# A change to a kernel

A Trainium2 kernel in Tile. Each change is traced through the code before it is run; then its result is given, and at the end why.

## The inputs

From the reference program:

~~~python
D_MODEL = 1024
BATCH = 1
SEQ = 1024
DEPTH = 2
MIX_WIDTH = 2 * D_MODEL
HEAD_DIM = 64
BLOCK = 128
SWA_HEADS = (MIX_WIDTH // 4) // HEAD_DIM
SWA_KV_HEADS = SWA_HEADS // 4
SWA_WINDOW = 128
FOX_HEADS = (MIX_WIDTH // 4) // HEAD_DIM
SSM_HEAD_DIM = 64
SSM_HEADS = (MIX_WIDTH // 2) // SSM_HEAD_DIM
SSM_GROUPS = 2
SSM_STATE = 128
SSM_CONV = 4
SSM_CHUNK = 128
MEM_TOKENS = 256
MEM_HEADS = 4
MEM_HEAD_DIM = D_MODEL // MEM_HEADS
ROPE_THETA = 10000.0
EPS = 1e-6
NEG_INF = -1e30
SWA_W = SWA_HEADS * HEAD_DIM
SWA_KV_W = SWA_KV_HEADS * HEAD_DIM
FOX_W = FOX_HEADS * HEAD_DIM
SSM_W = SSM_HEADS * SSM_HEAD_DIM
SSM_BC_W = SSM_GROUPS * SSM_STATE
SSM_CONV_W = SSM_W + 2 * SSM_BC_W
IN_SPLITS = (SWA_W, SWA_KV_W, SWA_KV_W, SWA_W,
             FOX_W, FOX_W, FOX_W, FOX_HEADS, FOX_W,
             SSM_W, SSM_CONV_W, SSM_HEADS)
IN_W = SWA_W + 2 * SWA_KV_W + SWA_W + 4 * FOX_W + FOX_HEADS + SSM_W + SSM_CONV_W + SSM_HEADS
_drawn_inputs = setup_inputs
def setup_inputs(seed: int = 0) -> dict:
    key = jax.random.key(seed)
    ks = jax.random.split(key, 20)
    f32 = jnp.float32
    def nrm(k, shape, scale):
        return jax.random.normal(k, shape, f32) * scale
    dt0 = jnp.exp(jax.random.uniform(ks[7], (DEPTH, SSM_HEADS), f32, np.log(1e-3), np.log(1e-1)))
    return {
        "x": nrm(ks[0], (BATCH, SEQ, D_MODEL), 1.0),
        "mem": nrm(ks[1], (BATCH, MEM_TOKENS, D_MODEL), 1.0),
        "norm_mix_w": 1.0 + nrm(ks[2], (DEPTH, D_MODEL), 0.02),
        "w_in": nrm(ks[3], (DEPTH, D_MODEL, IN_W), D_MODEL ** -0.5),
        "b_forget": jax.random.uniform(ks[4], (DEPTH, FOX_HEADS), f32, 1.0, 6.0),
        "swa_sinks": nrm(ks[5], (DEPTH, SWA_HEADS), 0.5),
        "conv_w": nrm(ks[6], (DEPTH, SSM_CONV, SSM_CONV_W), SSM_CONV ** -0.5),
        "conv_b": nrm(ks[8], (DEPTH, SSM_CONV_W), 0.02),
        "dt_bias": dt0 + jnp.log(-jnp.expm1(-dt0)),
        "a_log": jnp.log(jax.random.uniform(ks[9], (DEPTH, SSM_HEADS), f32, 1.0, 16.0)),
        "d_skip": 1.0 + nrm(ks[10], (DEPTH, SSM_HEADS), 0.1),
        "ssm_norm_w": 1.0 + nrm(ks[11], (DEPTH, SSM_W), 0.02),
        "w_out": nrm(ks[12], (DEPTH, MIX_WIDTH, D_MODEL), MIX_WIDTH ** -0.5),
        "norm_xq_w": 1.0 + nrm(ks[13], (DEPTH, D_MODEL), 0.02),
        "norm_mem_w": 1.0 + nrm(ks[14], (DEPTH, D_MODEL), 0.02),
        "w_mq": nrm(ks[15], (DEPTH, D_MODEL, D_MODEL), D_MODEL ** -0.5),
        "w_mk": nrm(ks[16], (DEPTH, D_MODEL, D_MODEL), D_MODEL ** -0.5),
        "w_mv": nrm(ks[17], (DEPTH, D_MODEL, D_MODEL), D_MODEL ** -0.5),
        "w_mo": nrm(ks[18], (DEPTH, D_MODEL, D_MODEL), D_MODEL ** -0.5),
        "final_norm_w": 1.0 + nrm(ks[19], (D_MODEL,), 0.02),
    }
def setup_inputs(seed=0):
    import zlib
    import numpy as np
    out = dict(_drawn_inputs(seed))
    spreads = {}
    factors = {'swa_sinks': 8.0,
     'ssm_norm_w': 3.573,
     'norm_xq_w': 8.0,
     'norm_mem_w': 8.0,
     'final_norm_w': 2.837}
    for name, (base, spread) in spreads.items():
        noise = np.random.default_rng([zlib.crc32(name.encode()), seed]).standard_normal(out[name].shape)
        drawn = base * np.exp(spread * noise) if base else spread * noise
        out[name] = __import__('jax').numpy.asarray(drawn.astype(out[name].dtype))
    for name, factor in factors.items():
        out[name] = (out[name] * factor).astype(out[name].dtype)
    return out
~~~

## The kernel

This version passes the check below. Parts that the changes do not touch are left out, as marked.

~~~python
from contextlib import ExitStack
from itertools import chain
import numpy as np
import concourse.bass as bass
from concourse import mybir
F32 = mybir.dt.float32
F32R = mybir.dt.float32r
BF16 = mybir.dt.bfloat16
AF = mybir.ActivationFunctionType
ALU = mybir.AluOpType
AX = mybir.AxisListType
PSUM = bass.MemoryType.PSUM
P = 128
D = 1024
T = 1024
L = 2
KT = D // P
NB = T // P
HALF = 512
# ... lines 20 to 25 stand in the diff
LAST = (3, 0)
PIECES = (344, 320, 342, 342, 340)
O_V, O_Z = 24, 664
def f(ap):
    return ap.bitcast(F32)
class Net:
    def __init__(self, ctx, tc, a, out):
# ... lines 33 to 36 left out
        self.ready, self.ratio, self.clock = set(), 1.0, 0.0
        self.alt = 0
        self.nb, self.ntp = 3, 2
    def psum(self):
        return self.tc.tile_pool(name=self.nm("pq"), bufs=1, reuse_waits="tile", space=PSUM)
    def pool(self, name, bufs=2, side=None):
        kw = {} if side is None else {"side": side}
        return self.tc.tile_pool(name=name, bufs=bufs, reuse_waits="tile", **kw)
    def nm(self, s):
        self.n += 1
        return f"{s}_{self.n}"
    def tile(self, pool, shape, dt, tag, bufs=None):
        kw = {} if bufs is None else {"bufs": bufs}
        return pool.tile(shape, dt, tag=tag, name=self.nm(tag), **kw)
    def dma(self, dst, src):
        if dst.dtype == F32R:
            dst, src = f(dst), f(src)
        self.nc.sync.dma_start(dst, src)
    def hi(self, out, in_, scale=None):
        if scale is None:
            self.nc.scalar.copy(out, in_)
        else:
            self.nc.scalar.activation(out, in_, AF.Copy, bias=0.0, scale=scale)
    def lo(self, out, in_, hi, scale=None, eng=None):
        if scale is not None:
# ... lines 62 to 67 stand in the diff
            wp, tag, n = (self.wp, "w", 5) if pool is None else (pool, "x", 3)
            st = self.tile(wp, [P, 512], F32, tag + "st", 3)
            self.dma(st, src[:, s * 512 : (s + 1) * 512])
            if first is not None and s == 0:
                self.dma(first, self.a["memT"][:, 0:2, :])
            hi = self.tile(wp, [P, 512], F32R, tag + "hi", n)
            lo = self.tile(wp, [P, 512], F32R, tag + "lo", n)
            self.hi(hi, st)
            self.lo(lo, st, hi, eng=self.nc.vector if self.alt_w and s or first is not None else self.nc.gpsimd)
            parts.append((hi, lo))
        return parts
    def mm3(self, ps, ahi, alo, bhi, blo, first, last):
        mm = self.nc.tensor.matmul
        mm(ps, ahi, bhi, start=first, stop=False)
        mm(ps, alo, bhi, start=False, stop=False)
        mm(ps, ahi, blo, start=False, stop=last)
    def acc(self):
        return self.tile(self.pp, [P, HALF], F32, "acc", 2)
    def ps(self, tag, bufs=1, n=HALF):
        return self.tile(self.pq, [P, n], F32, tag, bufs)
# ... lines 88 to 97 left out
    def persistent(self):
        tc, ctx = self.tc, self.ctx
        self.pp = ctx.enter_context(tc.tile_pool(name="pp", bufs=2, space=PSUM))
        self.cp = ctx.enter_context(tc.tile_pool(name="cp", bufs=1))
        self.wp = ctx.enter_context(tc.tile_pool(name="wp", bufs=5))
        self.hp = ctx.enter_context(tc.tile_pool(name="hp", bufs=1))
        dr = ctx.enter_context(tc.tile_pool(name="dr", bufs=1, space=bass.MemoryType.DRAM))
        def dram(name, shape, dt=F32):
            return self.tile(dr, shape, dt, name)
# ... lines 107 to 109 left out
        self.vD = dram("v_st", [10, P, NB, P], F32R)
        self.zD = dram("z_st", [NB, P, D])
        self.gD = dram("g_st", [8, P, T])
        self.xsD = dram("xs_st", [NB, P, D + 256])
# ... lines 114 to 116 left out
        self.srD = dram("sr_st", [NB, 4, 32, 512], F32R)
        self.oner = dram("ones_st", [2, T], F32R)
        self.xD = dram("x_st", [KT, P, T])
        self.kDs = [[dram(f"mk{l}_{s}", [P, KT, MT], F32R) for s in ("hi", "lo")] for l in range(L)]
        self.mvDs = [[dram(f"mv{l}_{s}", [P, 2, D], F32R) for s in ("hi", "lo")] for l in range(L)]
    def constants(self):
        nc = self.nc
        self.ones = self.const("ones", [P, P])
        nc.vector.memset(self.ones, 1.0)
        self.onecol = self.const("onecol", [P, 1])
        nc.vector.memset(self.onecol, 1.0 / D)
        self.mhalf = self.const("mhalf", [P, 4])
        nc.scalar.activation(self.mhalf, self.ones[:, :4], AF.Copy, bias=0.0, scale=-0.5)
        self.ident = self.const("ident", [P, P])
    def const(self, name, shape, dt=F32):
        return self.tile(self.cp, shape, dt, name)
    def setup(self):
# ... lines 134 to 146 stand in the diff
        self.cdec = const("cdec", [P, NB, 16])
        with self.pool("su", 1) as pool:
            nmask = self.tile(pool, [P, P], F32, "nmask")
            self.dma(nmask, a["nmask"])
            nc.vector.tensor_copy(self.nmaskb, nmask)
    def fixed_rows(self):
        nc, a = self.nc, self.a
        with self.pool("fr", 1) as pool:
# ... lines 155 to 164 left out
            for c in range(NB):
                self.dma(self.srD[c].rearrange("b r t -> (b r) t"), zero[:, :512])
            for b in range(4):
                self.dma(self.slD[b, 0:2, :], oner)
                self.dma(self.srD[:, b, 2:10, :].rearrange("c r t -> r c t"), indr[:, None, :].to_broadcast([8, NB, 512]))
# ... lines 170 to 178 left out
    def spread(self, pool, ps, nch, rr):
        nc = self.nc
        with self.tc.high_priority(100):
# ... lines 182 to 186 left out
            B3 = [P, nch, P]
            nc.vector.tensor_tensor(
                out=dg[:, :nch], in0=self.ident[:, None, :].to_broadcast(B3),
                in1=rs[:, :nch, None].to_broadcast(B3), op=ALU.mult,
            )
        self.rs = rs
        yield (self.clock + 5.0,)
        n = nch * P
        pb = self.tp()
        nc.tensor.matmul(pb[:, :n], self.ones, dg[:, :nch].rearrange("p c d -> p (c d)"), start=True, stop=True)
# ... lines 197 to 207 left out
    def normed(self, pool, x, wcol, rr, n, hi, lo):
# ... lines 209 to 213 left out
        self.lo(lo, t[:, :n], hi, eng=nc.gpsimd if self.alt else nc.vector)
    def norm_half(self, pool, xs, accs, w, half):
        yield (self.clock + 3.0,)
        rr = yield from self.rstd(pool, accs, HALF)
        c = slice(half * HALF, (half + 1) * HALF)
        for k in range(KT):
            self.normed(pool, xs[k], w[:, k : k + 1], rr, HALF, self.hhi[:, k, c], self.hlo[:, k, c])
    def load_w(self, pool, src, n, tag):
        t = self.tile(pool, [P, n], F32, tag, 1)
        self.dma(t, src)
        return t
# ... lines 225 to 259 left out
    def proj_half(self, ws, half):
        return (yield from self.proj(ws, slice(half * HALF, (half + 1) * HALF), HALF))
    def proj(self, ws, c, n):
        ps = self.acc()[:, :n]
        for k in range(KT):
            whi, wlo = ws[k // 4]
            s = slice((k % 4) * P, (k % 4 + 1) * P)
            self.mm3(ps, whi[:, s], wlo[:, s], self.hhi[:, k, c], self.hlo[:, k, c], k == 0, k == KT - 1)
            yield 0.64 * n / HALF
        return ps
    def tokmaj(self, l, pools, first, norm):
        nc = self.nc
        mm = nc.tensor.matmul
        W = max(PIECES)
        with self.pool("tm", 2, side="right") as pool:
            self.fdt = self.tile(pool, [P, NB, 24], F32, "fdt", 1)
            ws = {}
            def load(pc):
                n = PIECES[pc]
                hi = self.tile(pool, [P, KT, W], F32R, "tmh")
                lo = self.tile(pool, [P, KT, W], F32R, "tml")
                src = self.a[f"w_tm{pc}"][l]
                for k in range(0, KT, 2):
                    st = self.tile(pool, [P, 2, W], F32, "tms", 3)
                    self.dma(st[:, :, :n], src[:, k : k + 2, :])
                    o = hi[:, k : k + 2, :n]
                    self.hi(o, st[:, :, :n])
                    self.lo(lo[:, k : k + 2, :n], st[:, :, :n], o, eng=nc.gpsimd)
                ws[pc] = (hi, lo)
            def run(pc, c):
                n = PIECES[pc]
                hi, lo = ws[pc]
                ps = self.acc() if c % 2 else self.big()
                cs = slice(c * P, (c + 1) * P)
                for k in range(KT):
                    mm(ps[:, :n], self.hhi[:, k, cs], hi[:, k, :n], start=k == 0, stop=False)
                    mm(ps[:, :n], self.hhi[:, k, cs], lo[:, k, :n], start=False, stop=False)
                    mm(ps[:, :n], self.hlo[:, k, cs], hi[:, k, :n], start=False, stop=k == KT - 1)
                    yield n / 800
                if pc < 2:
# ... lines 300 to 303 left out
                    self.lo(vt[:, :, 1, :], src5, vt[:, :, 0, :])
# ... lines 305 to 310 left out
                else:
                    z0 = sum(PIECES[:pc]) - O_Z
                    zt = self.tile(pool, [P, W], F32, "zt")
                    nc.scalar.activation(zt[:, :n], ps[:, :n], AF.Tanh, scale=0.5)
                    nc.vector.scalar_tensor_tensor(zt[:, :n], zt[:, :n], 1.0, ps[:, :n], ALU.add, ALU.mult)
                    self.dma(self.zD[c, :, z0 : z0 + n], zt[:, :n])
# ... lines 317 to 320 left out
            def gate_z():
                for pc in range(2, len(PIECES)):
                    load(pc)
                    for c in range(NB):
# ... lines 325 to 328 left out
            self.ratio, self.nb, self.alt_w = 0.0, 1, False
# ... lines 330 to 332 left out
                self.fixed_rows()
            self.run(values(1))
            self.weave(self.gates(l), gate_z())
    def gates(self, l):
        nc, a = self.nc, self.a
# ... lines 338 to 343 stand in the diff
            ab = self.tile(pool, W, F32, "gab")
            nc.scalar.activation(ab, x, AF.Abs)
            e = self.tile(pool, W, F32, "ge")
            nc.scalar.activation(e, ab, AF.Exp, scale=-1.0)
            den = self.tile(pool, W, F32, "gden")
            nc.vector.tensor_scalar(out=den, in0=e, scalar1=2.0, scalar2=None, op0=ALU.add)
            nc.vector.reciprocal(den, den)
            z = self.tile(pool, W, F32, "gz")
            nc.vector.tensor_tensor(out=z, in0=e, in1=den, op=ALU.mult)
            z2 = self.tile(pool, W, F32, "gz2")
            nc.vector.tensor_tensor(out=z2, in0=z, in1=z, op=ALU.mult)
            p = self.tile(pool, W, F32, "gp")
# ... lines 356 to 360 left out
            lf = self.tile(pool, [P, NB, 8], F32, "glf")
            nc.vector.scalar_tensor_tensor(lf, x[:, :, :8], 0.0, p[:, :, :8], ALU.min, ALU.subtract)
            nc.vector.scalar_tensor_tensor(self.dt, x[:, :, 8:], 0.0, p[:, :, 8:], ALU.max, ALU.add)
            yield (self.clock + 16.0,)
            ps = self.big()
            for c in range(NB):
                nc.tensor.matmul(ps[:8, c * P : (c + 1) * P], lf[:, c, :], self.triu, start=True, stop=True)
# ... lines 368 to 370 left out
            for c in range(1, NB):
# ... lines 372 to 377 left out
            self.lo(cr[:, 3, :], cum, cr[:, 2, :])
            nc.vector.tensor_scalar(out=cr[:, 0:2, :], in0=f(cr[:, 2:4, :]), scalar1=-1.0, scalar2=None, op0=ALU.mult)
            self.dma(self.cD, cr)
            an = self.load_w(pool, a["a_log"][l], 16, "gan")
            nc.scalar.activation(an, an, AF.Exp)
            dA = self.tile(pool, [P, NB, 16], F32, "gdA")
            nc.vector.scalar_tensor_tensor(
# ... lines 385 to 391 stand in the diff
                yield 0.2
                yield (self.clock + 1.2,)
            ps = self.big()
            for c in range(NB):
                nc.tensor.matmul(ps[:16, c * P : (c + 1) * P], dA[:, c, :], self.triu, start=True, stop=True)
# ... lines 397 to 399 left out
            self.lo(ar[:, 3, :], ps[:16, :], ar[:, 2, :])
            nc.vector.tensor_scalar(out=ar[:, 0:2, :], in0=f(ar[:, 2:4, :]), scalar1=-1.0, scalar2=None, op0=ALU.mult)
            for b in range(4):
                h4 = slice(4 * b, 4 * b + 4)
# ... lines 404 to 409 left out
    def gate(self, l, t, w, halves=(0, 1)):
        nc = self.nc
        ws = self.wload(self.a["w_fm"][l, w])
        for half in halves:
            c = slice(half * HALF, (half + 1) * HALF)
# ... lines 415 to 422 left out
    def gated_out(self, pool, t, es, half):
        nc = self.nc
        c = slice(half * HALF, (half + 1) * HALF)
        if (t, half) == LAST:
            G = self.gate_last
            nc.vector.scalar_tensor_tensor(G, self.ys[:, c], 0.5, G, ALU.mult, ALU.mult)
            hi, lo = self.early_ys[t]
            self.hi(hi, G)
            self.lo(lo, G, hi)
# ... lines 432 to 436 left out
    def load_ys(self, tiles, order, half):
        for i, t in enumerate(order):
            hi, lo = tiles[t]
            self.dma(f(lo), self.yD[t, :, half * HALF : (half + 1) * HALF])
            self.hi(hi, f(lo))
            self.lo(lo, f(lo), hi, eng=self.nc.gpsimd if i % 2 else self.nc.vector)
# ... lines 443 to 445 left out
    def fox_project(self, l, pool, t):
        a = self.a
        Q1, Q2, K1, K2 = [
            [self.tile(pool, [P, T], F32R, nme, 3) for _ in range(2)] for nme in ("q1", "q2", "k1", "k2")
        ]
        vs = [self.tile(pool, [P, NB, P], F32R, "vs", 2) for _ in range(2)]
# ... lines 452 to 461 left out
        def staged(w, half, scale):
            ps = yield from self.proj_half(w, half)
            st = self.tile(pool, [P, HALF], F32, "stg", 3)
            self.hi(st, ps, scale)
            return st
        for half in range(2):
            c = slice(half * HALF, (half + 1) * HALF)
            st = yield from staged(wq, half, 0.125)
            for e in range(2):
                src = st[64 * e : 64 * e + 64, :]
                self.hi(Q1[e][0:64, c], src)
                self.lo(Q2[e][0:64, c], src, Q1[e][0:64, c])
                self.copy2(Q1[e][64:128, c], f(Q1[e][0:64, c]))
        for half in range(2):
            c = slice(half * HALF, (half + 1) * HALF)
            st = yield from staged(wk, half, None)
# ... lines 478 to 482 left out
    def fox_scores(self, pool, t, e, i):
        nc = self.nc
        mm = nc.tensor.matmul
        Q1, Q2, K1, K2, _ = self.state["fox", t]
# ... lines 487 to 509 left out
    def fox_turn(self, pool, Ps, kb, last):
# ... lines 511 to 525 left out
        self.lo(pl[:, c0:], pt[:, c0:], ph[:, c0:])
        return ph, pl
    def fox_attend(self, l, pool):
        mm = self.nc.tensor.matmul
        rows = [(t, e, i) for t in range(4) for e in range(2) for i in range(NB)]
        probs = {}
        ys = self.ys
        def scores(r):
            if r < len(rows):
# ... lines 535 to 539 left out
                at[r] = self.clock + 2.5 + 0.45 * (i + 1)
        at = {}
        yield from scores(0)
        yield from scores(1)
        for u in range(len(rows) // 2):
# ... lines 545 to 547 left out
            yield (at[2 * u + 1],)
            Ps = [probs.pop(2 * u), probs.pop(2 * u + 1)]
# ... lines 550 to 552 left out
            def pv(kb, p):
                for p_ in p:
                    for d in range(2):
                        o = 2 * (1 - d) * P
                        mm(
# ... lines 558 to 560 left out
            for kb in range(0, nk, 2):
                p = self.fox_turn(pool, Ps, kb, kb == nk - 2)
                t_ = self.clock + TURN
# ... lines 564 to 576 left out
            if i == NB - 2:
                if e == 0:
                    yield f"foxg{t}"
                for half in range(2):
                    self.gated_out(pool, 4 + t, slice(64 * e, 64 * e + 64), half)
    def swa_setup(self, l, pool):
        nc, a = self.nc, self.a
        self.cos = self.tile(pool, [P, T], F32, "k2", 3)
# ... lines 585 to 590 stand in the diff
    def roped(self, pool, w, half, scale):
        nc = self.nc
        c = slice(half * HALF, (half + 1) * HALF)
        ps = yield from self.proj_half(w, half)
        qs = self.tile(pool, [P, HALF], F32, "stg", 3)
# ... lines 596 to 606 left out
    def swa_keys(self, l, pool):
        self.swa_setup(l, pool)
        K1 = [self.tile(pool, [P, T], F32R, "k1", 3) for _ in range(2)]
        vs = [self.tile(pool, [P, NB, P], F32R, "vs", 2) for _ in range(2)]
# ... lines 611 to 614 left out
        for half in range(2):
            c = slice(half * HALF, (half + 1) * HALF)
            kr = yield from self.roped(pool, wk, half, None)
            for g in range(2):
                src = kr[64 * g : 64 * g + 64, :]
                self.hi(K1[g][0:64, c], src)
                self.lo(K1[g][64:128, c], src, K1[g][0:64, c])
    def swa_project(self, l, pool, t):
# ... lines 623 to 628 left out
        for half in range(2):
            c = slice(half * HALF, (half + 1) * HALF)
            qr = yield from self.roped(pool, wq, half, 0.125)
            for e in range(2):
# ... lines 633 to 635 left out
                self.lo(Q2[e][0:64, c], src, Q1[e][0:64, c])
    def swa_scores(self, pool, t, i):
        nc = self.nc
        mm = nc.tensor.matmul
# ... lines 640 to 645 left out
        q = slice(i * P, (i + 1) * P)
        for e in range(2):
            o = S[:, e * 256 : (e + 1) * 256]
            mm(o, Q1[e][:, q], K1[:, k0 : k0 + 256], start=True, stop=False)
            mm(o, Q2[e][0:64, q], K1[0:64, k0 : k0 + 256], start=False, stop=True)
        for e in range(2):
            nc.vector.tensor_tensor_reduce(
                out=Pt[:, e, :], in0=S[:, e * 256 : (e + 1) * 256], in1=self.band[:, min(i, 1), :], scale=1.0,
# ... lines 654 to 665 left out
        nc.gpsimd.tensor_tensor(out=Pt, in0=Pt, in1=mx[:, 5, :, None].to_broadcast([P, 2, 256]), op=ALU.mult)
# ... lines 667 to 680 left out
    def swa_attend(self, l, pool, early):
        mm = self.nc.tensor.matmul
        units = [(t, i) for t in range(4) for i in range(NB)]
        probs, at, pos = {}, {}, {}
# ... lines 685 to 734 left out
    def mixer(self, l):
# ... lines 736 to 743 left out
        at = ats.enter_context(self.pool("at", 2))
        cw = self.conv_setup(l)
        self.ys = self.tile(at, [P, T], F32, "ys", 1)
        cs = [slice(0, HALF), slice(HALF, T)]
# ... lines 748 to 794 left out
        def main():
# ... lines 796 to 809 left out
            self.ratio = 1.45
            with self.pool("sl", 1) as sl:
                yield from self.ssd_scan(l, sl, late)
        self.run(self.noted("fox0", self.fox_project(l, at, 0)))
# ... lines 814 to 832 left out
    def conv_turn(self):
        nc = self.nc
        t, half, th, _ = self.late.pop(0)
# ... lines 836 to 841 left out
    def conv(self, l, wb, t):
# ... lines 843 to 847 left out
        for half in range(2):
            c = slice(half * HALF, (half + 1) * HALF)
# ... lines 850 to 871 left out
            if t < 10:
                self.late.append((t, half, th, self.clock + 9.0))
    def conv_turns(self):
        while self.late and self.late[0][3] < self.clock:
            self.conv_turn()
            yield 0.43
            yield (self.clock + 2.0,)
    def load_bc(self, pool, c):
        bc = self.tile(pool, [P, 4, P], F32, "bc", 1)
        self.dma(bc, self.bcD[:, :, c * P : (c + 1) * P])
        r = self.tile(pool, [P, 512], F32R, "SR", 1)
        self.dma(r, self.srD[c].rearrange("b r t -> (b r) t"))
        return bc, r
    def ssd_scan(self, l, sl, late):
        nc, a = self.nc, self.a
# ... lines 887 to 907 stand in the diff
                mm(
                    df[:, q * HALF : (q + 1) * HALF], SL[o : o + 32, cs], r[o : o + 32, :],
                    start=True, stop=True, tile_position=(o, 0),
                )
            cb = self.ps("pt")
            mm(cb[:, :P], bc[:, g, :], bc[:, 2 + g, :], start=True, stop=True)
            W = self.tile(sl, [P, 8, P], F32, "W", 2)
# ... lines 915 to 960 stand in the diff
                for m in (0, 64):
                    mm(
                        yd[m : m + 64, h * 64 : (h + 1) * 64], W[:, h, m : m + 64], xd[:, h, :],
# ... lines 964 to 970 stand in the diff
            yield 1.2
# ... lines 972 to 978 stand in the diff
            nc.vector.tensor_scalar(out=ss[:, 2:3], in0=ss[:, 2:3], scalar1=1.0 / D, scalar2=EPS, op0=ALU.mult, op1=ALU.add)
            nc.gpsimd.tensor_tensor(out=ss[:, 3:4], in0=ss[:, 2:3], in1=self.mhalf[:, 0:1], op=ALU.pow)
# ... lines 981 to 987 stand in the diff
                    nc.tensor.transpose(pt[:, k * P : (k + 1) * P], Ys[q][:, k * P : (k + 1) * P], self.ident)
                p3 = pt.rearrange("p (k d) -> p k d", d=P)
                o = self.hhi[:, 4 * q : 4 * q + 4, cs]
                self.hi(o, p3)
                self.lo(self.hlo[:, 4 * q : 4 * q + 4, cs], p3, o)
                yield 0.5
                yield (self.clock + TURN,)
            self.ready.add(f"c{c}")
        units = [(c, g) for c in range(NB) for g in range(2)]
        at = {}
        load(0)
# ... lines 999 to 1017 stand in the diff
    def memnorm(self, pool, tmp):
        nc = self.nc
        mt = self.mt
        nch = MT // P
        sums = []
        for k in range(0, KT, 2):
            sq = [self.tile(tmp, [P, MT], F32, "msq", 8) for _ in range(2)]
# ... lines 1025 to 1035 left out
        self.mrs = self.const("mrs", [P, nch])
        nc.vector.tensor_copy(self.mrs, self.rs[:, :nch])
    def memw(self, l, pool):
# ... lines 1039 to 1043 left out
        for k in range(KT):
            self.hi(nhi[:, k, :], self.mt[:, k, :], w[:, k : k + 1])
            self.lo(nlo[:, k, :], self.mt[:, k, :], nhi[:, k, :], w[:, k : k + 1])
        return nhi, nlo
    def memkv(self, l, pool, w0):
        nc, a = self.nc, self.a
        mm = nc.tensor.matmul
# ... lines 1051 to 1054 left out
        def keys(t, ps):
# ... lines 1056 to 1060 left out
            self.lo(kl, kf, kh, eng=nc.gpsimd)
            self.dma(self.kDs[l][0][:, t, :], kh)
            self.dma(self.kDs[l][1][:, t, :], kl)
        def values(pc, c, ps):
# ... lines 1065 to 1068 left out
            self.lo(vl, ps, vh, r)
            self.dma(self.mvDs[l][0][:, c, pc * MT : (pc + 1) * MT], vh)
            self.dma(self.mvDs[l][1][:, c, pc * MT : (pc + 1) * MT], vl)
        def put(fn, *args):
            todo.append((fn, args))
            while todo and self.mrr is not None:
                g, b = todo.pop(0)
                g(*b)
        for t in range(KT):
            ws = w0[t] if t < len(w0) else self.wload(a["w_mk"][l, t], (None, pool)[t % 2])
            ps = acc(t)[:, :MT]
            for k in range(KT):
                whi, wlo = ws[k // 4]
                s = slice((k % 4) * P, (k % 4 + 1) * P)
                self.mm3(ps, whi[:, s], wlo[:, s], nhi[:, k, :], nlo[:, k, :], k == 0, k == KT - 1)
# ... lines 1084 to 1088 left out
        for pc in range(4):
            ws = self.wload(a["w_mv"][l, pc, 0]) + self.wload(a["w_mv"][l, pc, 1], pool)
            for c in range(2):
                ps = acc(c)[:, :MT]
                cs = slice(c * P, (c + 1) * P)
                for k in range(KT):
                    whi, wlo = ws[k // 2]
                    s = slice((k % 2) * MT, (k % 2 + 1) * MT)
                    mm(ps, nhi[:, k, cs], whi[:, s], start=k == 0, stop=False)
                    mm(ps, nhi[:, k, cs], wlo[:, s], start=False, stop=False)
                    mm(ps, nlo[:, k, cs], whi[:, s], start=False, stop=k == KT - 1)
                    yield 0.33
                put(values, pc, c, ps)
    def outproj(self, pool, tag, l, half, s, ys, order, xin, after=None, pair=False, last=None):
        a = self.a
        c = slice(half * HALF, (half + 1) * HALF)
        for ms in ((0, 1), 2, 3, 4, 5, 6, 7) if pair else range(KT):
            ms = ms if pair and ms == (0, 1) else (ms,)
            xt, ws, ps = {}, {}, {}
            for m in ms:
                xt[m] = self.tile(pool, [P, HALF], F32, *tag)
# ... lines 1110 to 1125 left out
    def out_c(self, l, half, pool, tag, atag, sq):
# ... lines 1127 to 1130 left out
        def after(m, xt):
            self.sqadd((pool, *sq), accs, xt, m == 0, HALF)
            xs.append(xt)
        ys = [(self.hhi[:, k, c], self.hlo[:, k, c]) for k in range(KT)]
        yield from self.outproj(pool, tag, l, half, 1, ys, range(KT), self.xD, after)
    def tail(self, l, fp):
# ... lines 1137 to 1142 left out
        self.ratio = 0.0
        self.weave(self.norm_half(pool, *self.sums[0], wq, 0), self.out_c(l, 1, pool, ("xt", 10), ("nac", 2), ("nsq", 2)))
        fp.close()
        with self.pool("ma", 2) as ma:
# ... lines 1147 to 1156 left out
            def scores(half, h):
# ... lines 1158 to 1185 left out
                nc.gpsimd.tensor_tensor(out=Pt, in0=Pt, in1=mx[:, 3, :, None].to_broadcast([P, 4, 256]), op=ALU.mult)
                return Pt, vv
            def turn(Pt, k):
# ... lines 1189 to 1194 left out
                self.lo(pl, pt, ph)
                return ph, pl
            def values(half, h, d, vv, pts):
                c = slice(half * HALF, (half + 1) * HALF)
                po = self.pv()
                ds = slice(d * P, (d + 1) * P)
                for k in range(2):
                    self.mm3(po, vv[0][:, k, ds], vv[1][:, k, ds], *pts[k], k == 0, k == 1)
                m = 2 * h + d
                self.hi(self.hhi[:, m, c], po)
                self.lo(self.hlo[:, m, c], po, self.hhi[:, m, c])
            def attend(half):
                nxt = yield from scores(half, 0)
                yield (self.clock + 6.0,)
                for h in range(4):
                    Pt, vv = nxt
                    p0 = turn(Pt, 0)
                    yield 0.43
                    if h < 3:
                        nxt = yield from scores(half, h + 1)
                    else:
                        yield (self.clock + 1.2,)
                    p1 = turn(Pt, 1)
                    yield 0.43
                    yield (self.clock + 1.2,)
# ... lines 1220 to 1223 left out
            def add(half, m, w, xt, accs, c):
                n = c.stop - c.start
                ps = yield from self.proj(w, slice(half * HALF + c.start, half * HALF + c.stop), n)
                nc.vector.tensor_tensor(out=xt[:, c], in0=ps, in1=xt[:, c], op=ALU.add)
                self.sqadd((pool, "nsq", 2), accs[:, c], xt[:, c], m == 0, n)
            def finish(half, tiles):
# ... lines 1230 to 1232 left out
                for m in tiles:
                    xt = self.tile(pool, [P, HALF], F32, "xt", 10)
                    xs.append(xt)
                    self.dma(xt, self.xD[m, :, half * HALF : (half + 1) * HALF])
                    w = self.wload(a["w_mo"][l, m])
                    yield from add(half, m, w, xt, accs, slice(0, HALF))
                    if not last:
                        self.dma(self.xD[m, :, half * HALF : (half + 1) * HALF], xt)
            def close(half, c, lag=3.0):
                xs, accs = self.sums[half]
                yield (self.clock + lag,)
                rr = yield from self.rstd(pool, accs[:, c], c.stop - c.start)
                for m in (0, 2, 1, 3, 5, 4, 6, 7):
# ... lines 1246 to 1249 left out
                        )
                        nc.gpsimd.tensor_tensor(out=x, in0=x, in1=rr, op=ALU.mult)
                    else:
                        nc.vector.scalar_tensor_tensor(x, x, wn[:, m : m + 1], rr, ALU.mult, ALU.mult)
                    o = self.out[m * P : (m + 1) * P, half * HALF + c.start : half * HALF + c.stop]
# ... lines 1255 to 1261 stand in the diff
            if not last:
                self.weave(self.norm_half(pool, *self.sums[0], wn, 0), finish(1, range(KT)))
                return tl, (), self.norm_half(pool, *self.sums[1], wn, 1)
            self.weave(close(0, slice(0, HALF)), finish(1, range(KT - 1)))
            xs, accs = self.sums[1]
            m = KT - 1
            xt = self.tile(pool, [P, HALF], F32, "xt", 10)
            xs.append(xt)
            self.dma(xt, self.xD[m, :, HALF:])
            w = self.wload(a["w_mo"][l, m])
            q = [slice(0, MT), slice(MT, HALF)]
            self.run(add(1, m, w, xt, accs, q[0]))
            self.weave(close(1, q[0], 1.4), add(1, m, w, xt, accs, q[1]))
# ... lines 1275 to 1289 left out
    def start(self):
# ... lines 1291 to 1305 left out
        def norms():
            yield (self.clock + 3.0,)
            yield from self.memnorm(pool, xp_)
            wn = self.load_w(xp_, a["norm_mix_w"][0], KT, "wn")
            for half in range(2):
                c = slice(half * HALF, (half + 1) * HALF)
                accs = self.tile(xp_, [P, HALF], F32, "nac", 2)
                xs = []
                for m in range(KT):
                    xt = self.tile(xp_, [P, HALF], F32, "xt", 8)
                    self.dma(xt, a["xT"][m, :, c])
                    xs.append(xt)
                    self.sqadd((xp_, "nsq", 3), accs, xt, m == 0, HALF)
                    yield (self.clock + 1.2,)
                if half == 0:
                    self.setup()
                yield (self.clock + 7.0,)
                yield from self.norm_half(xp_, xs, accs, wn, half)
        self.ratio = 0.0
# ... lines 1325 to 1328 left out
def _arrange(i):
# ... lines 1330 to 1334 left out
    def col(w):
        return c(np.swapaxes(w.reshape(w.shape[:-1] + (w.shape[-1] // P, P)), -1, -2))
# ... lines 1337 to 1340 left out
    def rep(w):
        return c(np.broadcast_to(w[:, None, :], (L, P, w.shape[-1])))
# ... lines 1343 to 1399 left out
~~~

## The check

Each version is built for the chip and then run in the instruction-level simulator with its race detector on. The run must end, and the outputs must be finite and agree with the reference within bounds. A version can fail by a data race, a semaphore race, a deadlock, NaN or inf, wrong values, a read of memory that it has not written, or a refusal by the build. The simulator fills memory that was never written with NaN and refuses most reads of bytes that still belong to an earlier tile. Tile gives a tile its slot at its first write; tiles of one tag take their slots in the order in which the code first writes them, while other ready work may be reordered; a deadlock over slots is found when the kernel is built.

## Change 1, to the kernel above

~~~diff
--- before.py
+++ after.py
@@ -20,6 +20,7 @@
 MT = 256
 EPS = 1e-6
 NEG = -1e30
+PACE = 7.5
 TURN = 2.2
 T_QB, T_KB, T_GB, T_QA, T_KA, T_GA, T_XBC = 0, 4, 8, 12, 16, 17, 21
 N_FM = 33
@@ -62,6 +63,11 @@
             self.nc.vector.scalar_tensor_tensor(out, in_, scale, f(hi), ALU.mult, ALU.subtract)
         else:
             (eng or self.nc.vector).tensor_tensor(out=out, in0=in_, in1=f(hi), op=ALU.subtract)
+    def split(self, pool, x, tag, bufs):
+        hi, lo = (self.tile(pool, list(x.shape), F32R, f"{tag}{n}", bufs) for n in "hl")
+        self.hi(hi, x)
+        self.lo(lo, x, hi)
+        return hi, lo
     def wload(self, src, pool=None, first=None):
         parts = []
         for s in range(2):
@@ -134,13 +140,9 @@
         nc, a, const = self.nc, self.a, self.const
         self.triu = const("triu", [P, P])
         self.dma(self.triu, a["triu"])
-        self.slow = const("slow", [P, P])
-        self.dma(self.slow, a["slow"])
         self.identb = const("identb", [P, P], BF16)
         nc.vector.tensor_copy(self.identb, self.ident)
         self.nmaskb = const("nmaskb", [P, P], BF16)
-        self.band = const("band", [P, 2, 2 * P])
-        self.dma(self.band, a["band"])
         self.dt = const("dt", [P, NB, 16])
         self.E = const("E", [P, NB, 16])
         self.dst = const("dst", [P, NB, 16])
@@ -338,6 +340,7 @@
         with self.pool("gt", 1) as pool:
             W = [P, NB, 24]
             bias = self.load_w(pool, a["fdt_bias"][l], 24, "gbias")
+            slow = self.load_w(pool, a["slow"], P, "gslow")
             x = self.tile(pool, W, F32, "gx")
             bb = bias[:, None, :].to_broadcast(W)
             nc.vector.tensor_tensor(out=x, in0=self.fdt, in1=bb, op=ALU.add)
@@ -385,7 +388,7 @@
                 dA, self.dt, -1.0, an[:, None, :].to_broadcast([P, NB, 16]), ALU.mult, ALU.mult
             )
             dA2 = dA.rearrange("p c h -> p (c h)")
-            for m, dst in ((self.triu, self.E), (self.slow, self.dst), (self.ones, self.cdec)):
+            for m, dst in ((self.triu, self.E), (slow, self.dst), (self.ones, self.cdec)):
                 ps = self.tp()
                 nc.tensor.matmul(ps[:, :P], m, dA2, start=True, stop=True)
                 nc.scalar.activation(dst.rearrange("p c h -> p (c h)"), ps[:, :P], AF.Exp)
@@ -585,6 +588,8 @@
         self.dma(self.cos, a["cos"])
         self.sin = self.tile(pool, [P, T], F32, "k2", 3)
         self.dma(self.sin, a["sin"])
+        self.band = self.tile(pool, [P, 2, 2 * P], F32, "band", 1)
+        self.dma(self.band, a["band"])
         self.snk = self.load_w(pool, a["sinks"][l], 8, "snk")
         self.nsk = self.tile(pool, [P, 8], F32, "nsk", 1)
         nc.vector.tensor_scalar(out=self.nsk, in0=self.snk, scalar1=-1.0, scalar2=None, op0=ALU.mult)
@@ -887,21 +892,34 @@
         mm = nc.tensor.matmul
         B3 = [P, 8, 64]
         SL, dsk = self.SL, self.dsk
-        carry = [None, None]
+        carry, parts, BC, xts = [None, None], [None, None], {}, {}
         chunks = {}
         def flat(t):
             return t.rearrange("p h d -> p (h d)")
         def load(c):
-            xc = self.tile(sl, [P, D + 256], F32, "xc", 2)
+            xc = self.tile(sl, [P, D + 256], F32R, "xc", 2)
             self.dma(xc, self.xsD[c])
             bc, r = self.bcs.pop(c, None) or self.load_bc((self.er, sl)[c % 2], c)
-            z = self.tile(sl, [P, D], F32, "z", 2)
-            self.dma(z, self.zD[c])
-            chunks[c] = xc, bc, r, z, self.tile(sl, [P, 4], F32, "ss", 3), []
+            chunks[c] = xc, bc, r, self.tile(sl, [P, 4], F32, "ss", 3), []
+        def split_bc(c):
+            xc, bc = chunks[c][:2]
+            b = self.tile(sl, [P, 256], F32R, "bs", 1), xc[:, D:]
+            self.hi(b[0], f(b[1]))
+            self.lo(b[1], f(b[1]), b[0])
+            BC[c] = b, self.split(sl, bc[:, 2:4, :].rearrange("p g l -> p (g l)"), "cs", 1)
+        def split_x(c, g, xd):
+            xt = self.tile(sl, B3, F32, "sx", 1)
+            nc.gpsimd.tensor_tensor(
+                out=xt, in0=xd, in1=self.dst[:, c, 8 * g : 8 * g + 8, None].to_broadcast(B3), op=ALU.mult
+            )
+            xts[c, g] = self.split(sl, xt, "sx", 1)
         def before(c, g):
             cs = slice(c * P, (c + 1) * P)
             hs = slice(8 * g, 8 * g + 8)
-            xc, bc, r, z, ss, Ys = chunks[c]
+            xc, bc, r, ss, Ys = chunks[c]
+            xc = f(xc)
+            z = self.tile(sl, [P, HALF], F32, "z", 3)
+            self.dma(z, self.zD[c, :, g * HALF : (g + 1) * HALF])
             df = self.ps("df", 1, 1024)
             for q in range(2):
                 o = 32 * (2 * g + q)
@@ -915,46 +933,51 @@
             W2 = W.rearrange("p h l -> p (h l)")
             nc.scalar.activation(W2, df, AF.Relu, scale=-1.0)
             nc.scalar.activation(W2, W2, AF.Exp, scale=-1.0)
-            cbm = self.tile(sl, [P, P], F32, "cbm", 2)
+            cbm = self.tile(sl, [P, P], F32, "cbm", 1)
             nc.vector.tensor_tensor(out=cbm, in0=cb[:, :P], in1=self.triu, op=ALU.mult)
             nc.vector.tensor_tensor(out=W, in0=W, in1=cbm[:, None, :].to_broadcast([P, 8, P]), op=ALU.mult)
             x3 = xc[:, 512 * g : 512 * g + 512].rearrange("p (h d) -> p h d", d=64)
             xd = self.tile(sl, B3, F32, "xd", 2)
             nc.gpsimd.tensor_tensor(out=xd, in0=x3, in1=self.dt[:, c, hs, None].to_broadcast(B3), op=ALU.mult)
-            xt = None
-            if c < NB - 1:
-                xt = self.tile(sl, B3, F32, "sx", 2)
-                nc.gpsimd.tensor_tensor(out=xt, in0=xd, in1=self.dst[:, c, hs, None].to_broadcast(B3), op=ALU.mult)
             Y = self.tile(sl, [P, HALF], F32, "Y", 4)
             Yg = Y.rearrange("p (h d) -> p h d", d=64)
             nc.gpsimd.tensor_tensor(out=Yg, in0=x3, in1=dsk[:, hs, None].to_broadcast(B3), op=ALU.mult)
-            return W, xd, xt, Y, Yg
-        def after(c, g, W, xd, xt, Y, Yg):
+            return W, xd, Y, Yg, z
+        def after(c, g, following, W, xd, Y, Yg, zg):
             hs = slice(8 * g, 8 * g + 8)
-            xc, bc, r, z, ss, Ys = chunks[c]
+            ss, Ys = chunks[c][3:]
+            bs, cs = BC[c]
+            gs = slice(g * P, (g + 1) * P)
             if c > 0:
                 yo = self.ps("yo")
-                mm(yo, bc[:, 2 + g, :], flat(carry[g]), start=True, stop=True)
-                t1 = self.tile(sl, B3, F32, "t1", 2)
+                self.mm3(yo, cs[0][:, gs], cs[1][:, gs], *map(flat, parts[g]), True, True)
+                t1 = self.tile(sl, B3, F32, "t1", 1)
                 nc.vector.tensor_tensor(
                     out=t1, in0=yo.rearrange("p (h d) -> p h d", d=64),
                     in1=self.E[:, c, hs, None].to_broadcast(B3), op=ALU.mult,
                 )
                 nc.gpsimd.tensor_tensor(out=Yg, in0=Yg, in1=t1, op=ALU.add)
-                yield 0.9
+                yield 0.65
             if c < NB - 1:
                 st = self.ps("st")
-                mm(st, xc[:, D + g * P : D + (g + 1) * P], flat(xt), start=True, stop=True)
-                new = self.tile(sl, B3, F32, f"ca{g}", 2)
+                self.mm3(st, bs[0][:, gs], bs[1][:, gs], *map(flat, xts.pop((c, g))), True, True)
+                new = carry[g] or self.tile(sl, B3, F32, f"ca{g}", 1)
                 if c == 0:
                     nc.scalar.copy(flat(new), st)
                 else:
                     nc.gpsimd.tensor_tensor(
-                        out=new, in0=carry[g], in1=self.cdec[:, c, hs, None].to_broadcast(B3), op=ALU.mult
+                        out=new, in0=new, in1=self.cdec[:, c, hs, None].to_broadcast(B3), op=ALU.mult
                     )
                     nc.vector.tensor_tensor(out=flat(new), in0=flat(new), in1=st, op=ALU.add)
                 carry[g] = new
-                yield 0.9
+                parts[g] = self.split(sl, new, f"cp{g}", 1)
+                yield 0.65
+            if following:
+                (c1, g1), xd1 = following
+                if g1 == 0:
+                    split_bc(c1)
+                if c1 < NB - 1:
+                    split_x(c1, g1, xd1)
             yield (at[c, g],)
             yd = self.ps("yd")
             for h in range(8):
@@ -964,7 +987,6 @@
                         start=True, stop=True, tile_position=(0, m),
                     )
             nc.vector.tensor_tensor(out=Y, in0=yd, in1=Y, op=ALU.add)
-            zg = z[:, 512 * g : 512 * g + 512]
             nc.vector.scalar_tensor_tensor(Y, Y, 0.5, zg, ALU.mult, ALU.mult)
             nc.scalar.activation(zg, Y, AF.Square, accum_out=ss[:, g : g + 1])
             Ys.append(Y)
@@ -972,7 +994,7 @@
             at["Y", c] = self.clock
         def finish(c):
             cs = slice(c * P, (c + 1) * P)
-            _, _, _, _, ss, Ys = chunks.pop(c)
+            _, _, _, ss, Ys = chunks.pop(c)
             if c == 4:
                 yield "ab0"
             nc.vector.tensor_tensor(out=ss[:, 2:3], in0=ss[:, 0:1], in1=ss[:, 1:2], op=ALU.add)
@@ -981,7 +1003,7 @@
             for q in range(2):
                 Y = Ys[q]
                 nc.vector.scalar_tensor_tensor(Y, Y, ss[:, 3:4], nw[:, q * HALF : (q + 1) * HALF], ALU.mult, ALU.mult)
-            yield (at["Y", c] + 11.0,)
+            yield (at["Y", c] + 9.0,)
             for q in range(2):
                 pt = self.ps("pt")
                 for k in range(4):
@@ -999,19 +1021,25 @@
         nw = self.load_w(sl, a["ssm_norm_w"][l], D, "snw")
         yield (self.clock + 14.0,)
         nxt = before(0, 0)
+        split_bc(0)
+        split_x(0, 0, nxt[1])
         yield 0.7
         at[0, 0] = self.clock + 6.0
+        pace = self.clock + 3.5
         for i, (c, g) in enumerate(units):
-            cur = nxt
+            cur, following = nxt, None
+            yield (pace,)
+            pace = self.clock + PACE
             if i == 2:
                 late()
             if i + 1 < len(units):
                 if g == 0 and c + 1 < NB:
                     load(c + 1)
                 nxt = before(*units[i + 1])
+                following = units[i + 1], nxt[1]
                 yield 0.7
                 at[units[i + 1]] = self.clock + 6.0
-            yield from after(c, g, *cur)
+            yield from after(c, g, following, *cur)
             if g == 0 and c > 0:
                 yield from finish(c - 1)
         yield from finish(NB - 1)
@@ -1255,7 +1283,7 @@
                     (nc.scalar if m % 2 else nc.sync).dma_start(o, x)
             self.ratio = 0.0
             self.weave(self.norm_half(pool, *self.sums[1], wq, 1), project(0))
-            self.ratio = 1.65
+            self.ratio = 1.6
             self.weave(attend(0), project(1))
             self.weave(attend(1), finish(0, range(KT)))
             self.ratio = 0.0
~~~

### Trace

1. Hunks in order.
- `PACE = 7.5`: a new constant.
- `split`: allocates F32R tiles tagged `{tag}h` and `{tag}l`, then one ScalarE copy and one VectorE subtract.
- `setup`: `slow` (512 B) and `band` (2048 B) leave the pool `cp`.
- `gates`: `slow` is loaded into pool `gt`, tag `gslow`.
- `swa_setup`: `band` is loaded under tag `band`, one slot.
- `ssd_scan`: `xc` becomes F32R. `z` becomes three half-width slots, loaded in `before`. `split_bc` and `split_x` are added. `cbm`, `t1`, `ca0`, `ca1`, `sx` drop to one slot. New tags are `bs`, `csh`, `csl`, `sxh`, `sxl`, `cp0h`, `cp0l`, `cp1h`, `cp1l`. The `yo` and `st` products become `mm3`. `after` takes `following`.
- The finish delay becomes 9.0, a pace wait joins the unit loop, and the tail ratio becomes 1.6.

2. Moved constants. Who writes `slow` before its read? `load_w(pool, a["slow"], P, "gslow")` writes all [128,128] in the same `gates` call, and the loop reads the local name. The `gt` pool has one slot per tag and one `gslow` tile per call. For `band`, `self.dma(self.band, a["band"])` stands in `swa_setup`, called first thing in `swa_keys`. `swa_scores` reads `self.band[:, min(i, 1), :]`. Its lifetime is that of `snk` and `nsk`, from the same pool argument. Each layer makes a new tile and rebinds the attribute. The lines between the caller of `swa_keys` and the attend stage are left out, but no printed line reads the old constants earlier.

3. Tuple shapes. `chunks[c] = xc, bc, r, ss, Ys` has five fields. `before` unpacks five, `chunks[c][:2]` gives `xc, bc`, `chunks[c][3:]` gives `ss, Ys`, and `finish` unpacks five. `before` returns `W, xd, Y, Yg, z`. `after(c, g, following, *cur)` receives exactly these, with `z` as `zg`. `nxt[1]` is `xd`, so `split_x(0, 0, nxt[1])` and `following = units[i + 1], nxt[1]` carry the right tile. This closes.

4. `xc` as F32R. `self.dma(xc, self.xsD[c])` takes the branch that bitcasts both sides to F32, so 1280 equal-sized elements move. `before` rebinds `xc = f(xc)`, so the GpSimd products still read F32. Is columns 1024..1279 used raw in a matmul? `bs[1]` is `xc[:, D:]`, and `self.lo(b[1], f(b[1]), b[0])` rewrites all 256 columns as F32R before `mm3`. The high copy reads the same bytes first: `self.hi(b[0], f(b[1]))`. The subtract depends on `b[0]`, hence on that copy having finished, so the in-place write cannot overtake it. Input and output addresses coincide element for element. Step-1 access with equal starts gives no half-shifted overlap. `load_ys` has the same DMA-through-`f(lo)` and in-place residual form. Both SBUF inputs begin at partition 0, so the different-quadrant hang named in the Trainium skill's VectorE page has no such pair here.

5. Does anything else need the original B columns? `cb` takes `bc[:, g, :]` and `bc[:, 2 + g, :]`, from the separate `bc` tile. The x half uses `512 * g : 512 * g + 512`, at most column 1023. The clobber touches neither.

6. First trips. `load(0)`, `before(0,0)`, `split_bc(0)`, `split_x(0,0,xd)`. Then i=0: `load(1)`, `before(0,1)`, `after(0,0)`. There `st` uses `BC[0]` and `xts.pop((0,0))`. `carry[0]` is None, so `ca0` is created and ScalarE fills it. `parts[0]` is split from it. Following is (0,1): `split_x(0,1)`, and no `split_bc`. i=1: `before(1,0)`, `after(0,1)` fills `carry[1]`, then `split_bc(1)` and `split_x(1,0)`. i=2: `after(1,0)` reads `cs` of chunk 1 and `parts[0]`; both exist.

7. One-slot tags. Can `bs` or `csh` be overwritten while needed? `split_bc(c+1)` is called in `after(c,1)` after both `mm3` calls of that unit, the last readers of chunk c. `split_x(next)` likewise follows `st` of the current unit. In c=3,g=1: `yo` reads `parts[1]` from c=2, `st` reads `sxh/sxl`, then `parts[1]` is split anew. All readers of the old tile are written earlier than the new first write, so a slot wait has only earlier work to wait on. No later tile is needed for a release. This closes the slot-cycle question.

8. In-place carry. `new = carry[g] or self.tile(...)` reuses one tile. GpSimd multiplies it, VectorE adds `st`. The copies in `parts[g]` are separate tiles, so `yo` at the next chunk reads the split state and not the one being updated. Readers of the old `new` are the two split instructions; Tile tracks these write-after-read dependencies. Cross-engine waits therefore exist. GpSimd never touches `st`, which is PSUM.

9. Last trips. Unit (6,1) has following (7,0): `split_bc(7)` runs, and `split_x` is skipped since 7 < 7 fails. `after(7,0)` reads `BC[7]` and parts from chunk 6, and skips `st`, so `xts` is not popped. `after(7,1)` has `following` None. The pops cover c 0..6, exactly the keys made.

10. `z`, `Y`, `xd`, `bc`. `z` of i+1 is written while i is live: two live of three slots, released by the Square activation that overwrites `zg`. The slice `zD[c, :, g*512:(g+1)*512]` equals the former on-chip slice. `xd` has two live in two slots. `Y` has four live before `finish(c - 1)`, as many as its slots. `load(c+1)` reuses the `bc` slot of c-1, whose readers ended in `split_bc(c-1)`, `before(c-1,1)`.

11. Operands and numbers. `cs[0][:, gs]` and `bs[0][:, gs]` are [128,128] F32R, `map(flat, parts[g])` gives two [128,512] F32R. `mm3(..., True, True)` starts on the first and stops on the third product, one 2 KiB bank. High times high, low times high and high times low are summed, leaving out only low times low. That closes the accuracy worry at the level the other projections use.

12. Space in `sl`: `bs` +1024, `csh/csl` +2048, `sx` family +2048, `z` −2048, `cbm` −512, `t1` −2048, `ca` −4096, `cp` tags +8192. The sum is +4608 B per partition. `slow` returns 512 B and `band` moves from one live pool to another, so the scan grows by at most 4096 B. Other pools are left out, so the total cannot be formed.

13. Scheduling yields. `yield (pace,)` and the changed delays alter interleaving only. One concern: `finish` overwrites `self.hhi` columns. Are projections possibly moved behind it? `ssd_scan` sits last in the printed part of `main`, and the pace only delays `finish`. That keeps earlier readers earlier. The weave itself is left out.

14. Weighing. No printed line gives a fault. The riskiest new access is the in-place residual in `xc[:, D:]`; it closes by `self.lo(b[1], f(b[1]), b[0])` depending on the copy and preceding every `mm3` on `bs`. The remaining risk is the growth of at most 4096 B and the unseen weave. The forecast is that the version passes.

Verdict before the run: it passes the check (chance of passing: 84 in 100).

### Result

The version passed the check.

## Why change 1 passed

A near version deadlocked:

~~~text
DeadlockException: Deadlock detected!
Tile bc_2000_10219 (needed by I-10220, InstDMACopy from kernel.py::54) is waiting for a slot of tag 'bc' of pool 'er' (bufs=1); all of that tag's slots are held by bc_1878_9702.
Tile SR_2001_10221 (needed by I-10222, InstDMACopy from kernel.py::54) is waiting for a slot of tag 'SR' of pool 'er' (bufs=1); all of that tag's slots are held by SR_1879_9704.
Tile ca0_1896_9747 (needed by I-9748, InstTensorTensor from kernel.py::965) is waiting for a slot of tag 'ca0' of pool 'sl' (bufs=1); all of that tag's slots are held by ca0_1851_9557.
[cut]
~~~

From that version to this one (the hunks that bear on the fault; 12 others are left out):

~~~diff
--- before.py
+++ after.py
@@ -958,17 +961,22 @@
             if c < NB - 1:
                 st = self.ps("st")
-                self.mm3(st, bs[0][:, gs], bs[1][:, gs], *map(flat, xt), True, True)
-                new = self.tile(sl, B3, F32, f"ca{g}", 1)
+                self.mm3(st, bs[0][:, gs], bs[1][:, gs], *map(flat, xts.pop((c, g))), True, True)
+                new = carry[g] or self.tile(sl, B3, F32, f"ca{g}", 1)
                 if c == 0:
                     nc.scalar.copy(flat(new), st)
                 else:
                     nc.gpsimd.tensor_tensor(
-                        out=new, in0=carry[g], in1=self.cdec[:, c, hs, None].to_broadcast(B3), op=ALU.mult
+                        out=new, in0=new, in1=self.cdec[:, c, hs, None].to_broadcast(B3), op=ALU.mult
                     )
                     nc.vector.tensor_tensor(out=flat(new), in0=flat(new), in1=st, op=ALU.add)
                 carry[g] = new
-                if c < NB - 1:
-                    parts[g] = self.split(sl, new, f"cp{g}", 1)
+                parts[g] = self.split(sl, new, f"cp{g}", 1)
                 yield 0.65
+            if following:
+                (c1, g1), xd1 = following
+                if g1 == 0:
+                    split_bc(c1)
+                if c1 < NB - 1:
+                    split_x(c1, g1, xd1)
             yield (at[c, g],)
             yd = self.ps("yd")
~~~

The easiest place to break was the carry, whose tags `ca0` and `ca1` drop from two slots to one. The passing version takes `new = carry[g] or self.tile(sl, B3, F32, f"ca{g}", 1)` and multiplies with `in0=new`, so the tile is created only at c = 0 and later updated in its own slot.

The near version made a fresh tile at every chunk and multiplied with `out=new, in0=carry[g]`. At c = 1, g = 0 that instruction is the first write of the new tile and also a reader of the old one. It needs the only slot, which cannot be released until it has itself run. The message names this: `ca0_1896_9747`, needed by I-9748, an InstTensorTensor, waits for `ca0_1851_9557`. Line 965, counted from the hunk, is that GpSimd multiply. The waits on `bc` and `SR` are likely downstream of it.

The rule comes from the message and from the stated build rule that a tile gets its slot at its first write. The kernel before the change used the same out-of-place multiply, and its two slots per tag protected it. The two versions also differ in where the splits are written and in 12 hunks left out; whether the near version would pass with the carry alone repaired is not run.

On a chip. No chip run of this version is shown, and a pass in the simulator leaves that open.

The trace in hindsight. Step 8 decided it by noting that one tile is reused in place, but it asked only about data order and never about the single slot that an out-of-place multiply would need twice. Its "Readers of the old `new` are the two split instructions" is false: the GpSimd multiply reads it too, through `in0=new`, and that reader is what locked the near version. Step 7 tested `bs`, `cs`, `sx` and `cp` soundly but not `ca`. Step 12's +4608 B recounts correctly; its 4096 B is only an upper bound, since its "from one live pool to another" rests on left-out lines. Step 13 also rests on the unseen weave, and its "That keeps earlier readers earlier" does not follow: it weighs only the pace, while the same change cuts the wait in `finish` from 11.0 to 9.0 and two yields from 0.9 to 0.65, which can bring `finish` forward. The pass settles both doubts, space and weave, for the build and simulator. Step 14 ranked the `xc` residual above the carry.

To carry over. When a change cuts a tag from two slots to one, check whether the first write of each new tile of that tag also reads the previous tile; if it does, it waits for itself. An in-place update of one tile avoids that, as here; so did the second slot.
